# Gated-delta-rule triangular inverse: T at each doubling level obtained by transposing U instead of a separate dT product, with step list, fills and drain table adapted

A Trainium2 kernel in raw Bass, reviewed for correctness before it was run.

## The reference

~~~python
import jax, jax.numpy as jnp
from jax import lax
import numpy as np
D_MODEL = 2048
BATCH = 1
SEQ = 256
DEPTH = 1
CHUNK = 64
EPS = 1e-6
A_HEADS = 8
A_DK = 128
A_DV = 128
A_CONV = 4
A_QK = A_HEADS * A_DK
A_V = A_HEADS * A_DV
B_HEADS = 4
B_DK = 128
B_DV = 256
B_GATE_RANK = 16
B_GATE_NORM = 16.0
B_QK = B_HEADS * B_DK
B_V = B_HEADS * B_DV
N_GROUPS = 4
EXP_PER_GROUP = 8
N_EXPERTS = N_GROUPS * EXP_PER_GROUP
TOPK_IN_GROUP = 2
D_FF_EXPERT = 512
ROW_BLOCK = 128
IN_SPLITS = (A_QK, A_QK, A_V, A_V, A_HEADS, A_HEADS,
             B_QK, B_QK, B_V, B_V, B_GATE_RANK, D_MODEL, D_MODEL)
IN_COLS = 2 * A_QK + 2 * A_V + 2 * A_HEADS + 2 * B_QK + 2 * B_V + B_GATE_RANK + 2 * D_MODEL
kernel_name = "hybrid_gdn_gla_hiermoe_block"
def _rmsnorm(x, w):
    xf = x.astype(jnp.float32)
    y = xf * lax.rsqrt(jnp.mean(xf * xf, axis=-1, keepdims=True) + EPS)
    return (y * w.astype(jnp.float32)).astype(x.dtype)
def _l2norm(x):
    xf = x.astype(jnp.float32)
    return xf * lax.rsqrt(jnp.sum(xf * xf, axis=-1, keepdims=True) + EPS)
def _split_cols(z):
    idx, acc = [], 0
    for s in IN_SPLITS[:-1]:
        acc += s
        idx.append(acc)
    return jnp.split(z, idx, axis=-1)
def _heads(t, n):
    b, s, _ = t.shape
    return t.reshape(b, s, n, -1).transpose(0, 2, 1, 3)
def _causal_depthwise_conv(x, w):
    k, c = w.shape
    return lax.conv_general_dilated(
        x, w[:, None, :].astype(x.dtype), window_strides=(1,), padding=[(k - 1, 0)],
        dimension_numbers=("NWC", "WIO", "NWC"), feature_group_count=c)
def _gated_delta_rule(q, k, v, beta, g):
    bsz, nh, s, dk = q.shape
    dv = v.shape[-1]
    n, c = s // CHUNK, CHUNK
    f32 = jnp.float32
    q = q.astype(f32).reshape(bsz, nh, n, c, dk) * (dk ** -0.5)
    k = k.astype(f32).reshape(bsz, nh, n, c, dk)
    v = v.astype(f32).reshape(bsz, nh, n, c, dv)
    beta = beta.astype(f32).reshape(bsz, nh, n, c)
    gc = jnp.cumsum(g.astype(f32).reshape(bsz, nh, n, c), axis=-1)
    causal = jnp.tril(jnp.ones((c, c), bool))
    strict = jnp.tril(jnp.ones((c, c), bool), -1)
    decay = jnp.exp(jnp.where(causal, gc[..., :, None] - gc[..., None, :], -jnp.inf))
    kb = k * beta[..., None]
    a_strict = jnp.where(strict, jnp.einsum("bhnid,bhnjd->bhnij", kb, k) * decay, 0.0)
    eye = jnp.eye(c, dtype=f32)
    t_mat = lax.linalg.triangular_solve(eye + a_strict, jnp.broadcast_to(eye, a_strict.shape),
                                        left_side=True, lower=True)
    u = jnp.einsum("bhnij,bhnjd->bhnid", t_mat, v * beta[..., None])
    w = jnp.einsum("bhnij,bhnjd->bhnid", t_mat, kb * jnp.exp(gc)[..., None])
    qk = jnp.einsum("bhnid,bhnjd->bhnij", q, k) * decay
    q_dec = q * jnp.exp(gc)[..., None]
    g_last = gc[..., -1]
    k_dec = k * jnp.exp(g_last[..., None] - gc)[..., None]
    def step(state, xs):
        u_n, w_n, qk_n, qd_n, kd_n, gl_n = xs
        v_new = u_n - jnp.einsum("bhid,bhde->bhie", w_n, state)
        o = jnp.einsum("bhid,bhde->bhie", qd_n, state) + jnp.einsum("bhij,bhje->bhie", qk_n, v_new)
        state = state * jnp.exp(gl_n)[..., None, None] + jnp.einsum("bhid,bhie->bhde", kd_n, v_new)
        return state, o
    xs = tuple(jnp.moveaxis(t, 2, 0) for t in (u, w, qk, q_dec, k_dec, g_last))
    _, o = lax.scan(step, jnp.zeros((bsz, nh, dk, dv), f32), xs)
    return jnp.moveaxis(o, 0, 2).reshape(bsz, nh, s, dv)
def _gla_chunked(q, k, v, gk):
    bsz, nh, s, dk = q.shape
    dv = v.shape[-1]
    n, c = s // CHUNK, CHUNK
    f32 = jnp.float32
    def chunks(t, d):
        return jnp.moveaxis(t.astype(f32).reshape(bsz, nh, n, c, d), 2, 0)
    qs = chunks(q, dk) * (dk ** -0.5)
    ks = chunks(k, dk)
    vs = chunks(v, dv)
    bs = jnp.cumsum(chunks(gk, dk), axis=-2)
    causal = jnp.tril(jnp.ones((c, c), bool))[:, :, None]
    def step(state, xs):
        q_n, k_n, v_n, b_n = xs
        dmat = jnp.exp(jnp.where(causal, b_n[..., :, None, :] - b_n[..., None, :, :], -jnp.inf))
        attn = jnp.sum(q_n[..., :, None, :] * k_n[..., None, :, :] * dmat, axis=-1)
        o = jnp.einsum("bhij,bhje->bhie", attn, v_n) + jnp.einsum("bhid,bhde->bhie", q_n * jnp.exp(b_n), state)
        b_last = b_n[..., -1, :]
        state = state * jnp.exp(b_last)[..., None] + jnp.einsum(
            "bhid,bhie->bhde", k_n * jnp.exp(b_last[..., None, :] - b_n), v_n)
        return state, o
    _, o = lax.scan(step, jnp.zeros((bsz, nh, dk, dv), f32), (qs, ks, vs, bs))
    return jnp.moveaxis(o, 0, 2).reshape(bsz, nh, s, dv)
def _hier_moe(h, w_rg, b_rg, w_re, b_re, w1, w3, w2):
    bsz, s, d = h.shape
    t = bsz * s
    ht = h.reshape(t, d)
    lg = (ht @ w_rg).astype(jnp.float32) + b_rg.astype(jnp.float32)
    pg = jax.nn.softmax(lg, axis=-1)
    p_top, g_idx = lax.top_k(pg, 1)
    le = jnp.einsum("td,dge->tge", ht, w_re).astype(jnp.float32) + b_re.astype(jnp.float32)
    le_sel = jnp.take_along_axis(le, jnp.broadcast_to(g_idx[:, :, None], (t, 1, EXP_PER_GROUP)), axis=1)[:, 0]
    l2, e_idx = lax.top_k(le_sel, TOPK_IN_GROUP)
    gate = jax.nn.softmax(l2, axis=-1) * p_top
    expert = g_idx * EXP_PER_GROUP + e_idx
    n_assign = t * TOPK_IN_GROUP
    e_flat = expert.reshape(-1)
    tok_flat = jnp.repeat(jnp.arange(t, dtype=jnp.int32), TOPK_IN_GROUP)
    w_flat = gate.reshape(-1).astype(h.dtype)
    order = jnp.argsort(e_flat)
    e_s, tok_s, w_s = e_flat[order], tok_flat[order], w_flat[order]
    counts = jnp.bincount(e_flat, length=N_EXPERTS)
    start = jnp.cumsum(counts) - counts
    padded = (counts + ROW_BLOCK - 1) // ROW_BLOCK * ROW_BLOCK
    pad_end = jnp.cumsum(padded)
    pad_start = pad_end - padded
    dest = pad_start[e_s] + jnp.arange(n_assign) - start[e_s]
    n_rows = ((n_assign + ROW_BLOCK - 1) // ROW_BLOCK + N_EXPERTS) * ROW_BLOCK
    row_tok = jnp.zeros((n_rows,), jnp.int32).at[dest].set(tok_s)
    row_w = jnp.zeros((n_rows,), h.dtype).at[dest].set(w_s)
    n_blk = n_rows // ROW_BLOCK
    blk_exp = jnp.minimum(jnp.searchsorted(pad_end, jnp.arange(n_blk) * ROW_BLOCK, side="right"),
                          N_EXPERTS - 1)
    xs = ht[row_tok].reshape(n_blk, ROW_BLOCK, d)
    def expert_rows(args):
        xb, e = args
        return (jax.nn.silu(xb @ w1[e]) * (xb @ w3[e])) @ w2[e]
    yb = lax.map(expert_rows, (xs, blk_exp)).reshape(n_rows, d)
    out = jnp.zeros((t, d), h.dtype).at[row_tok].add(yb * row_w[:, None])
    return out.reshape(bsz, s, d)
def _layer(x, norm_mix, w_in, conv_a, a_log, dt_bias, a_norm, w_gk2, b_gk, b_norm,
           w_oa, w_ob, w_out, norm_ffn, w_rg, b_rg, w_re, b_re, w1, w3, w2):
    bsz, s, _ = x.shape
    h = _rmsnorm(x, norm_mix)
    z = h @ w_in
    aq, ak, av, az, abeta, aalpha, bq, bk, bv, bg, blr, mix_a, mix_b = _split_cols(z)
    qkv = jax.nn.silu(_causal_depthwise_conv(jnp.concatenate([aq, ak, av], axis=-1), conv_a))
    aq, ak, av = jnp.split(qkv, [A_QK, 2 * A_QK], axis=-1)
    beta = jax.nn.sigmoid(abeta.astype(jnp.float32)).transpose(0, 2, 1)
    g = (-jnp.exp(a_log.astype(jnp.float32))
         * jax.nn.softplus(aalpha.astype(jnp.float32) + dt_bias.astype(jnp.float32))).transpose(0, 2, 1)
    oa = _gated_delta_rule(_l2norm(_heads(aq, A_HEADS)), _l2norm(_heads(ak, A_HEADS)),
                           _heads(av, A_HEADS), beta, g).astype(x.dtype)
    oa = _rmsnorm(oa.transpose(0, 2, 1, 3), a_norm) * jax.nn.silu(az.reshape(bsz, s, A_HEADS, A_DV))
    ya = oa.reshape(bsz, s, A_V) @ w_oa
    gk = jax.nn.log_sigmoid((blr @ w_gk2 + b_gk).astype(jnp.float32)) / B_GATE_NORM
    ob = _gla_chunked(_heads(bq, B_HEADS), _heads(bk, B_HEADS), _heads(bv, B_HEADS),
                      _heads(gk, B_HEADS)).astype(x.dtype)
    ob = _rmsnorm(ob.transpose(0, 2, 1, 3), b_norm) * jax.nn.silu(bg.reshape(bsz, s, B_HEADS, B_DV))
    yb = ob.reshape(bsz, s, B_V) @ w_ob
    x = x + (jax.nn.sigmoid(mix_a) * ya + jax.nn.sigmoid(mix_b) * yb) @ w_out
    x = x + _hier_moe(_rmsnorm(x, norm_ffn), w_rg, b_rg, w_re, b_re, w1, w3, w2)
    return x
def setup_inputs(seed: int = 0) -> dict:
    key = jax.random.key(seed)
    ks = jax.random.split(key, 24)
    L, D = DEPTH, D_MODEL
    nrm = jax.random.normal
    dt = jnp.exp(jax.random.uniform(ks[4], (L, A_HEADS)) * (jnp.log(0.1) - jnp.log(0.001)) + jnp.log(0.001))
    return {
        "x": nrm(ks[0], (BATCH, SEQ, D), jnp.float32),
        "norm_mix": 1.0 + 0.01 * nrm(ks[1], (L, D)),
        "w_in": nrm(ks[2], (L, D, IN_COLS)) * D ** -0.5,
        "conv_a": nrm(ks[3], (L, A_CONV, 2 * A_QK + A_V)) * A_CONV ** -0.5,
        "a_log": jnp.log(jax.random.uniform(ks[5], (L, A_HEADS), minval=1.0, maxval=16.0)),
        "dt_bias": dt + jnp.log(-jnp.expm1(-dt)),
        "a_norm": 1.0 + 0.01 * nrm(ks[6], (L, A_DV)),
        "w_gk2": nrm(ks[7], (L, B_GATE_RANK, B_QK)) * B_GATE_RANK ** -0.5,
        "b_gk": 0.1 * nrm(ks[8], (L, B_QK)),
        "b_norm": 1.0 + 0.01 * nrm(ks[9], (L, B_DV)),
        "w_oa": nrm(ks[10], (L, A_V, D)) * A_V ** -0.5,
        "w_ob": nrm(ks[11], (L, B_V, D)) * B_V ** -0.5,
        "w_out": nrm(ks[12], (L, D, D)) * D ** -0.5,
        "norm_ffn": 1.0 + 0.01 * nrm(ks[13], (L, D)),
        "w_rg": nrm(ks[14], (L, D, N_GROUPS)) * D ** -0.5,
        "b_rg": 0.01 * nrm(ks[15], (L, N_GROUPS)),
        "w_re": nrm(ks[16], (L, D, N_GROUPS, EXP_PER_GROUP)) * D ** -0.5,
        "b_re": 0.01 * nrm(ks[17], (L, N_GROUPS, EXP_PER_GROUP)),
        "w1": nrm(ks[18], (L, N_EXPERTS, D, D_FF_EXPERT)) * D ** -0.5,
        "w3": nrm(ks[19], (L, N_EXPERTS, D, D_FF_EXPERT)) * D ** -0.5,
        "w2": nrm(ks[20], (L, N_EXPERTS, D_FF_EXPERT, D)) * D_FF_EXPERT ** -0.5,
        "norm_final": 1.0 + 0.01 * nrm(ks[21], (D,)),
    }
def reference(x, norm_mix, w_in, conv_a, a_log, dt_bias, a_norm, w_gk2, b_gk, b_norm,
              w_oa, w_ob, w_out, norm_ffn, w_rg, b_rg, w_re, b_re, w1, w3, w2, norm_final):
    for l in range(DEPTH):
        x = _layer(x, norm_mix[l], w_in[l], conv_a[l], a_log[l], dt_bias[l], a_norm[l], w_gk2[l],
                   b_gk[l], b_norm[l], w_oa[l], w_ob[l], w_out[l], norm_ffn[l], w_rg[l], b_rg[l],
                   w_re[l], b_re[l], w1[l], w3[l], w2[l])
    return _rmsnorm(x, norm_final)
_drawn_inputs = setup_inputs
def setup_inputs(seed=0):
    import zlib
    import numpy as np
    out = dict(_drawn_inputs(seed))
    spreads = {}
    factors = {'norm_mix': 3.005,
     'a_norm': 8.0,
     'b_norm': 4.419,
     'norm_ffn': 3.853,
     'b_rg': 64.0,
     'b_re': 39.336,
     'norm_final': 30.522}
    for name, (base, spread) in spreads.items():
        noise = np.random.default_rng([zlib.crc32(name.encode()), seed]).standard_normal(out[name].shape)
        drawn = base * np.exp(spread * noise) if base else spread * noise
        out[name] = __import__('jax').numpy.asarray(drawn.astype(out[name].dtype))
    for name, factor in factors.items():
        out[name] = (out[name] * factor).astype(out[name].dtype)
    return out
~~~

## The kernel before

This version passed the check below.

Parts that the change does not touch are left out, as marked.

~~~python
from contextlib import ExitStack
import concourse.bass as bass
from concourse import mybir
F32 = mybir.dt.float32
F32R = mybir.dt.float32r
I32 = mybir.dt.int32
ALU = mybir.AluOpType
ACT = mybir.ActivationFunctionType
AX = mybir.AxisListType
P = 128
D = 2048
SEQ = 256
NM = SEQ // P
KT = D // P
CB = 512
NC = D // CB
HT = KT // 2
SLOT = HT * CB
CT = 4
CHUNK = CT * CB
HALF = D // 2
BCH = KT // CT
EPS = 1e-6
A_HEADS, A_D, TAPS = 8, 128, 4
B_HEADS, B_DK, B_DV, RANK = 4, 128, 256, 16
GATE_NORM = 16.0
GH = 4
NG = A_HEADS // GH
GU = GH * NM
QSCALE = float(A_D) ** -0.5
AQ = A_HEADS * A_D
BQK, BV = B_HEADS * B_DK, B_HEADS * B_DV
C_AQ, C_AK, C_AV, C_AZ = 0, AQ, 2 * AQ, 3 * AQ
C_BETA = 4 * AQ
C_BQ = C_BETA + 2 * A_HEADS
C_BK = C_BQ + BQK
C_BV = C_BK + BQK
C_BG = C_BV + BV
C_LR = C_BG + BV
C_MA = C_LR + RANK
C_MB = C_MA + D
NSM = 2 * A_HEADS + RANK
LEVELS = [1 << i for i in range(7)]
GROUPS, EPG = 4, 8
NE = GROUPS * EPG
FF = 512
FT = FF // P
CAP = 64
PAIRS = NE // 2
NEG = -3.0e38
SMALL = 16 * 12
PRE = 2
BLOCKS = ([("gla", i, C_BQ + CB * i) for i in range(6)]
          + [("gdn0", i, c) for i, c in enumerate((C_AQ, C_AK, C_AV, C_AZ))]
          + [("gdn1", i, c + CB) for i, c in enumerate((C_AQ, C_AK, C_AV))]
          + [("gateB", i, C_MB + CB * i) for i in range(PRE)]
          + [("gdn1", 3, C_AZ + CB)]
          + [("gateA", i, C_MA + CB * i) for i in range(NC)])
RING_A = 4
NSPLIT = 3
RAW_M = 3
RING_M = 16
MS = CT * CB
PER_PAIR = 24
UNROLL = 2
EARLY_SLOTS = 10
GLA_STEPS = (["small", "cw", "smallT", "blrT", "gc", "gkT", "bqT", "bkT", "lv_eye"]
             + [f"lv{b}" for b in LEVELS] + ["kd", "bS", "bo0", "bo1", "obT0", "obT1"])
GDN_STEPS = (["zqT", "zkT", "zvT", "gcb", "ssq", "ktok", "vtok", "khT", "A", "PT", "Y1"]
             + [f"{w}{b}" for b in LEVELS[1:-1] for w in ("Y", "dU", "dT")]
             + ["Y64", "dU64", "wT", "u0", "S", "v1", "oi", "o", "oaT"])
STEPS = GLA_STEPS + [f"{s}.{g}" for g in range(NG) for s in GDN_STEPS]
FIRST_BLOCKS = 2
SPAN_BLOCKS = [7, 4 + PRE, 1 + NC]
SPANS = [
    {"small": 1, "smallT": 0, "cw": 1, "blrT": 2, "gc": 1, "gkT": 4, "bkT": 2, "lv_eye": 2, "lv1": 2, "lv2": 1,
     "lv4": 2, "lv8": 1, "lv16": 2, "lv32": 1, "lv64": 2, "kd": 1, "bo1": 3},
] + [
    {f"{k}.0": v for k, v in
     {"gcb": 9, "ssq": 2, "vtok": 1, "khT": 1, "PT": 1, "dT2": 1, "dT4": 1, "dT8": 1, "dT16": 1, "dT32": 1,
      "dU64": 1, "wT": 1, "o": 3}.items()},
    {f"{k}.1": v for k, v in
     {"gcb": 8, "ssq": 1, "vtok": 1, "khT": 1, "PT": 0, "dT2": 1, "dT4": 1, "dT8": 1, "dT16": 1, "dT32": 1,
      "dU64": 1, "wT": 1, "o": 2}.items()},
]
def fillers():
    out = {s: [] for s in STEPS}
    q = FIRST_BLOCKS * BCH
    for span, blocks in zip(SPANS, SPAN_BLOCKS):
        assert sum(span.values()) == blocks * BCH, span
        for s in STEPS:
            n = span.get(s, 0)
            out[s] = out[s] + list(range(q, q + n))
            q += n
    assert q == len(BLOCKS) * BCH
    return out
FILL = fillers()
def build(nc, x, norm_mix, w_in, conv_a, a_log, dt_bias, a_norm, w_gk2, b_gk, b_norm, w_oa, w_ob, w_out,
          norm_ffn, w_rg, b_rg, w_re, b_re, w1, w3, w2, norm_final, y):
    x_v = x[0].rearrange("(m p) d -> p m d", p=P)
    y_v = y[0].rearrange("(m p) d -> p m d", p=P)
    win_v = w_in[0].rearrange("(p k) n -> p k n", k=KT)
    wout_v = w_out[0].rearrange("(k p) n -> p k n", p=P)
    woa_v = w_oa[0].rearrange("(k p) n -> p k n", p=P)
    wob_v = w_ob[0].rearrange("(k p) n -> p k n", p=P)
    w1_v = w1[0].rearrange("e (p k) f -> e p (k f)", k=KT)
    w3_v = w3[0].rearrange("e (p k) f -> e p (k f)", k=KT)
    w2_v = w2[0].rearrange("e (p t) n -> e p (t n)", t=FT)
    w2_h = w2[0].rearrange("e (p t) n -> e p t n", t=FT)
    with ExitStack() as ctx:
        semaphores = {}
        def sem(name):
            if name not in semaphores:
                semaphores[name] = ctx.enter_context(nc.semaphore(name))
            return semaphores[name]
        FREE = 53200
        ARENA = nc.sbuf_base + (-nc.sbuf_base) % 32
        arena = ctx.enter_context(nc.sbuf_tensor("arena", [P, FREE], F32))
        rounds_i = ctx.enter_context(nc.sbuf_tensor("rounds_i", [P, 2], I32))
# ... lines 120 to 128 left out
        OAB = H1 + KT * SEQ
        oaT_f, at = cut(OAB, A_HEADS * SEQ)
        obT_f, at = cut(at, A_HEADS * SEQ)
        oaT = oaT_f.rearrange("p (k t) -> p k t", k=A_HEADS)
        obT = obT_f.rearrange("p (k t) -> p k t", k=A_HEADS)
        RM = at
        MIX = 6 * NM * CB + 12840 + 4 * NM * CB
        RA = RM + MIX
# ... lines 137 to 150 left out
        at = consts
        ident, at = cut(at, P)
        upT, at = cut(at, P)
        ones, at = cut(at, P)
        iota, at = cut(at, CAP)
        MASKS = at
        mask = {}
        for b in LEVELS:
            mask[b], at = cut(at, P)
        wsm, at = cut(at, KT * (GROUPS + NE))
# ... lines 161 to 201 left out
        TEMPS = at
        LAST = RM + MIX - 4 * NM * CB
# ... lines 204 to 206 left out
        names = {}
        def temps(base, sizes):
            at = base
            for n, s in sizes:
                names[n], at = cut(at, s)
# ... lines 212 to 217 left out
        temps(TEMPS, [("zT0", zpad), ("zT1", zpad), ("zT2", zpad), ("kbg", 1024), ("kdec", 512), ("nwT", 512),
                      ("aS", 512), ("gB", 1024), ("Dm", 1024), ("DT", 1024), ("L1", 1024), ("U", 1024), ("T", 1024),
                      ("Y", 1024)])
        names["inter"] = names["nwT"]
        convw = arena[0:TAPS, TEMPS:TEMPS + 3 * AQ]
        T_ = names
        def zsl(which, i):
            if which == "gateA":
                return gateA[:, :, i * CB:(i + 1) * CB]
            if which == "gateB":
                which, i = "gla", 4 + i
            base = {"gla": Z1, "gdn0": Z0, "gdn1": Z1}[which]
            return base[:, i * NM * CB:(i + 1) * NM * CB].rearrange("p (m n) -> p m n", m=NM)
        at = RM + EARLY_SLOTS * MS
        x1c = []
# ... lines 233 to 260 left out
        at = MASKS
        rt = {}
        for n, s in [("l", NM * (GROUPS + NE)), ("gm", NM), ("m1", 8), ("d", 8), ("ed", 8), ("den", 2), ("eqg", 8),
                     ("cumg", 8), ("fg", 8), ("restart_g", 8), ("restart_e", 64), ("eq1", 64), ("cum1", 64), ("f1", 64),
                     ("ls2", 64), ("m2", 8), ("eq2", 64), ("cum2", 64), ("f2", 64), ("dm", 8), ("e2", 8), ("s2", 8),
                     ("r2", 8), ("w1", 8), ("w2", 8), ("wa", 64), ("mx", 1), ("c1", 1), ("c2", 1), ("c3", 1),
                     ("ssq4", NM * (NC + 1))]:
            rt[n], at = cut(at, s)
        assert at <= MASKS + len(LEVELS) * P, at
        ssq4 = rt["ssq4"].rearrange("p (m c) -> p m c", m=NM)
        o_hi = [split_tensor(f"o{b}_hi", TEMPS + 4096 * i, 2048) for i, b in enumerate("ab")]
        o_lo = [split_tensor(f"o{b}_lo", TEMPS + 4096 * i + 2048, 2048) for i, b in enumerate("ab")]
        MRG = TEMPS + 8192
        tb = arena[:, MRG:MRG + NM * CB].rearrange("p (m n) -> p m n", m=NM)
        tyb = arena[:, MRG + 1024:MRG + 2048].rearrange("p (m n) -> p m n", m=NM)
        psum = ctx.enter_context(nc.psum_tensor("psum", [P, 8 * CB], F32))
        def bank(i, n=CB):
            return psum[:, i * CB:i * CB + n]
        def pair(step):
            return psum[:, (4 + 2 * (STEPS.index(step) % 2)) * CB:(4 + 2 * (STEPS.index(step) % 2)) * CB + 2 * CB]
        def drained(step):
            base, _, g = step.partition(".")
            g = int(g or 0)
            if base[0] == "Y" and base != "Y1":
                return "Y", 2 * (g * 6 + LEVELS.index(int(base[1:])))
            if base in ("Y1",) or base[:2] == "dU":
                return "U", g * 7 + (1 if base == "Y1" else LEVELS.index(int(base[2:])) + 1)
            if base[:2] == "dT":
                return "T", g * 6 + LEVELS.index(int(base[2:])) + 1
            if base[:2] == "lv":
                return "attn_tmp", (1 if base == "lv_eye" else LEVELS.index(int(base[2:])) + 2)
            alias = {"small": "small_t", "smallT": "zs", "o": "a_o", "bo0": "b_o", "bo1": "b_o", "obT0": "obT", "obT1": "obT",
                     "ssq": "ssqk", "S": "a_S", "kd": "kdtok", "gc": "gate_cols", "oi": "inter", "gkT": "gkx"}
            n = {"bo1": 2, "obT1": 2, "gc": 2}.get(base, 1)
            return alias.get(base, base), g + n
        def full(step):
            i = STEPS.index(step)
            return f"pair{i % 2}_full", i // 2 + 1
        def wait(eng, what):
            eng.wait_ge(sem(what[0]), what[1])
        U3 = "p (u t) -> p u t"
        def units(t, u=GU):
            return t.rearrange(U3, u=u)
        block = ctx.enter_context(nc.Block())
        CH_MIX = BCH * len(BLOCKS)
        MERGE, at_chunk = [], CH_MIX
        for c in list(range(PRE, NC)) + list(range(PRE)):
            a_at = at_chunk + (BCH if c >= PRE else 0)
            b_at = a_at + A_HEADS // CT
            at_chunk = b_at + A_HEADS // CT
            MERGE.append((c, a_at, b_at, at_chunk))
        CH_MERGE = at_chunk
        CHUNKS = CH_MERGE + BCH * NC
        def chunks_before(i):
            return FIRST_BLOCKS * BCH + sum(len(FILL[s]) for s in STEPS[:i])
# ... lines 316 to 418 left out
        def _(pool):
# ... lines 420 to 428 left out
            nc.gpsimd.affine_select(out=ident, in_=ident, compare_op=ALU.not_equal, fill=1.0, base=0,
                                    pattern=[[-1, P]], channel_multiplier=1).then_inc(sem("ident"), 1)
            link(nc.gpsimd.affine_select(out=upT, in_=upT, compare_op=ALU.is_ge, fill=0.0, base=0,
                                         pattern=[[1, P]], channel_multiplier=-1))
# ... lines 433 to 475 left out
            nc.gpsimd.tensor_tensor(rmf[:, 0:8], rms[:, 0:8], pw[:, 0:8], ALU.pow).then_inc(sem("b_rf"), 1)
            wait(pool, ("attn", len(LEVELS)))
            masks(upper=False)
            for g in range(NG):
# ... lines 480 to 504 left out
                for i, b in list(enumerate(LEVELS))[1:]:
                    if i >= 2:
                        wait(pool, full(f"Y{LEVELS[i - 2]}.{g}"))
                        if i == 2:
                            wait(pool, ("T", g * 6 + 1))
# ... lines 510 to 570 left out
        def _(act):
# ... lines 572 to 576 left out
            def evac(b):
# ... lines 578 to 583 left out
                if which == "gateA" and i == 0:
                    wait(act, ("oaT", 1))
                dst = zsl(which, i)
                for m in range(NM):
# ... lines 588 to 674 left out
            for g in range(NG):
# ... lines 676 to 706 left out
                result("khT" + s)
                nc.scalar.activation(T_["zT1"][:, 0:1024], pair("khT" + s), ACT.Copy).then_inc(sem("khT"), 1)
                for i, b in enumerate(LEVELS[1:]):
                    sp_.before(f"Y{b}" + s)
# ... lines 711 to 718 left out
                nc.scalar.activation(T_["nwT"], pair("wT" + s)[:, 0:512], ACT.Copy, scale=-1.0)\
                    .then_inc(sem("wT"), 1)
                result("u0" + s)
                vn = units(T_["T"])
                nc.scalar.activation(T_["T"][:, 0:512], pair("u0" + s)[:, 0:512], ACT.Copy).then_inc(sem("u0"), 1)
                result("S" + s)
                nc.scalar.activation(T_["aS"], pair("S" + s)[:, 0:512], ACT.Copy).then_inc(sem("a_S"), 1)
                result("v1" + s)
                nc.scalar.activation(T_["T"][:, 512:1024], pair("v1" + s)[:, 0:512], ACT.Copy).then_inc(sem("v1"), 1)
                nc.scalar.activation(T_["L1"], Zb[:, 3 * 1024:4 * 1024], ACT.Tanh, scale=0.5).then_inc(sem("tz"), 1)
                sp_.before("o" + s)
# ... lines 730 to 732 left out
            sp_.follow(CH_MIX)
            wait(act, ("oaT", NG))
            for i, o in enumerate((oaT_f, obT_f)):
                nc.scalar.activation(o_hi[i], o, ACT.Copy).then_inc(sem("o_hi"), 1)
# ... lines 737 to 835 left out
        def _(dve):
# ... lines 837 to 867 left out
            result("cw")
            nc.vector.tensor_copy(cw, pair("cw")[:, 0:96]).then_inc(sem("cw"), 1)
            dve.wait_ge(sem("small_in"), SMALL)
            wait(dve, ("zs", 1))
# ... lines 872 to 882 left out
            link(nc.vector.tensor_copy(gcol, pair("gc")[:, 0:half16]))
            tt(gdif, pair("gc")[:, half16:2 * half16], gcol, ALU.subtract).then_inc(sem("gate_cols"), 1)
            wait(dve, ("eg", 1))
            tt(beg, beta, eg, ALU.mult)
# ... lines 887 to 900 left out
            result("bkT")
            nc.vector.tensor_copy(T_["bkT"], pair("bkT")).then_inc(sem("bkT"), 1)
            result("lv_eye")
            tt(units(T_["attn"]), units(pair("lv_eye")), ident.unsqueeze(1).to_broadcast([P, GU, P]), ALU.mult)\
# ... lines 905 to 917 left out
            for i, b in enumerate(LEVELS):
# ... lines 919 to 926 left out
                tt(elo, ref, blo, ALU.subtract)
                tt(eup, bup, ref, ALU.subtract).then_inc(sem("bdist"), 1)
                dve.wait_ge(sem("bE"), i + 1)
                if i:
# ... lines 931 to 938 left out
            eu = T_["bE"].rearrange("p (h n t) -> p h n t", h=B_HEADS, n=NM)
            dve.wait_ge(sem("qkm"), len(LEVELS))
            nc.vector.tensor_copy(eu[:, :, 1, :], bu[:, :, 1, :])
            tt(eu[:, :, 0, :], bu[:, :, 0, P - 1:P].to_broadcast([P, B_HEADS, P]), bu[:, :, 0, :], ALU.subtract)\
                .then_inc(sem("edges"), 1)
            dve.wait_ge(sem("bE"), 8)
# ... lines 945 to 955 left out
            dve.wait_ge(sem("b_sq"), 1)
            nc.vector.reduce_sum(rms[:, 0:4], T_["bqT"].rearrange("p (h e) -> p h e", h=B_HEADS), axis=AX.X)
            link(nc.vector.reduce_sum(rms[:, 4:8], T_["bkT"].rearrange("p (h e) -> p h e", h=B_HEADS), axis=AX.X))
            ts(rms[:, 0:8], rms[:, 0:8], 1.0 / B_DV, EPS, ALU.mult, ALU.add).then_inc(sem("b_ms"), 1)
            wait(dve, ("b_rf", 1))
# ... lines 961 to 975 left out
            for g in range(NG):
# ... lines 977 to 985 left out
                if g:
                    result(f"oaT.{g - 1}")
                for i in range(3):
                    nc.vector.memset(zg[i][:, :, 0:TAPS - 1], 0.0)
                result("zkT" + s)
                nc.vector.tensor_copy(zg[1][:, :, TAPS - 1:], pair("zkT" + s).rearrange("p (h t) -> p h t", h=GH))\
                    .then_inc(sem("zkT"), 1)
                result("gcb" + s)
                for what, op, dst in (("Dn", ALU.max, "Dm"), ("DTn", ALU.min, "DT")):
                    link(tt(u4(T_[dst]), u4(pair("gcb" + s)), per_unit(gcol), ALU.subtract))
                    i = ts(T_[dst], T_[dst], 0.0, None, op)
                    i.then_inc(sem(what), 1)
                nc.vector.memset(rms[:, 15:16], 0.0).then_inc(sem("gcb"), 1)
                cwv = cw.rearrange("p (w h k) -> p w h k", w=3, h=A_HEADS)
                for w in range(3):
                    dve.wait_ge(sem("tap0"), 3 * g + w + 1)
                    c4 = c[w].rearrange("p (h t) -> p h t", h=GH)
                    for k in range(1, TAPS):
                        if k < 3:
                            sp_.before("ssq" + s, most=1)
                        for h in range(GH):
                            wk = cwv[:, w, g * GH + h, k:k + 1]
# ... lines 1008 to 1011 left out
                    i.then_inc(sem("conv"), 1)
                for w in range(3):
                    dve.wait_ge(sem("tconv"), 3 * g + w + 1)
                    stt(c[w], T_[f"zT{w}"][:, 0:1024], 1.0, c[w], ALU.add, ALU.mult).then_inc(sem("silu"), 1)
                result("ssq" + s)
                ts(ssqk, pair("ssq" + s)[:, 0:16], 4 * EPS, None, ALU.add).then_inc(sem("ssqk"), 1)
                wait(dve, ("rqk", g + 1))
                result("ktok" + s)
                tt(units(T_["zT0"][:, 0:1024]), units(pair("ktok" + s)),
                   rqk[:, 8:16].unsqueeze(2).to_broadcast([P, GU, P]), ALU.mult).then_inc(sem("ktok"), 1)
                result("vtok" + s)
                tt(u4(T_["zT2"][:, 0:1024]), u4(pair("vtok" + s)), per_unit(bhalf), ALU.mult)\
                    .then_inc(sem("vtok"), 1)
                result("A" + s)
                wait(dve, ("DA", g + 1))
                dve.wait_ge(sem("D1"), g + 1)
                tt(T_["gB"], pair("A" + s), T_["gB"], ALU.mult).then_inc(sem("L_first"), 1)
                tt(T_["Dm"], pair("A" + s), T_["Dm"], ALU.mult).then_inc(sem("A"), 1)
                result("PT" + s)
                wait(dve, ("DTm", g + 1))
                tt(T_["DT"], pair("PT" + s), T_["DT"], ALU.mult).then_inc(sem("PT"), 1)
                idb = ident.unsqueeze(1).to_broadcast([P, GU, P])
                result("Y1" + s)
                dve.wait_ge(sem("L_first"), g + 1)
                stt(units(T_["U"]), units(pair("Y1" + s)), -1.0, idb, ALU.mult, ALU.add).then_inc(sem("U"), 1)
                stt(units(T_["T"]), units(T_["gB"]), -1.0, idb, ALU.mult, ALU.add).then_inc(sem("T"), 1)
                for i, b in enumerate(LEVELS[1:]):
                    result(f"dU{b}" + s)
                    if b != 64:
                        result(f"dT{b}" + s)
                    dve.wait_ge(sem("U"), 7 * g + i + 1)
                    tt(T_["U"], T_["U"], pair(f"dU{b}" + s), ALU.subtract).then_inc(sem("U"), 1)
                    if b != 64:
                        dve.wait_ge(sem("T"), 6 * g + i + 1)
                        tt(T_["T"], T_["T"], pair(f"dT{b}" + s), ALU.subtract).then_inc(sem("T"), 1)
                    sp_.rest()
                result("oi" + s)
                tt(units(T_["inter"], GH), units(pair("oi" + s)[:, 0:512], GH),
                   mh(eg)[:, 1, hs_g].unsqueeze(2).to_broadcast([P, GH, P]), ALU.mult).then_inc(sem("inter"), 1)
                result("o" + s)
                nc.vector.tensor_copy(u4(T_["Y"])[:, :, 0, :], u4(pair("o" + s))[:, :, 0, :])
                dve.wait_ge(sem("inter"), g + 1)
                tt(u4(T_["Y"])[:, :, 1, :], u4(pair("o" + s))[:, :, 1, :], units(T_["inter"], GH), ALU.add)\
                    .then_inc(sem("a_o"), 1)
                dve.wait_ge(sem("tz"), g + 1)
                link(stt(T_["L1"], T_["L1"], 1.0, Zb[:, 3 * 1024:4 * 1024], ALU.add, ALU.mult))
                dve.wait_ge(sem("a_sq"), g + 1)
                nc.vector.reduce_sum(rms[:, 0:8], units(T_["zT1"][:, 0:1024]), axis=AX.X).then_inc(sem("a_ms"), 1)
                wait(dve, ("a_rf", g + 1))
                link(tt(units(T_["Y"]), units(T_["Y"]), rmf[:, 0:8].unsqueeze(2).to_broadcast([P, GU, P]), ALU.mult))
                tt(u4(T_["Y"]), u4(T_["Y"]), T_["L1"].rearrange("p (n h t) -> p h n t", h=GH, n=NM), ALU.mult)\
                    .then_inc(sem("a_out"), 1)
                if g == 0:
                    dve.wait_ge(sem("small_in"), SMALL)
                result("oaT" + s)
                ts(oaT[:, g * GH:(g + 1) * GH, :], pair("oaT" + s).rearrange("p (h t) -> p h t", h=GH), anorm, 0.5,
                   ALU.mult, ALU.mult).then_inc(sem("oaT"), 1)
            sp_.before(STEPS[-1])
            sp_.follow(CH_MIX)
            for i, o in enumerate((oaT_f, obT_f)):
                dve.wait_ge(sem("o_hi"), i + 1)
                tt(o_lo[i], o, o_hi[i].bitcast(F32), ALU.subtract).then_inc(sem("o_lo"), 1)
            def low_columns(j):
                c = MERGE[j][0]
                dve.wait_ge(sem("mTh"), j + 1)
                stt(hTl[:, CT * c:CT * (c + 1), :].rearrange("p k t -> p (k t)"), psum[:, 6 * CB:8 * CB], 0.5,
                    hTh[:, CT * c:CT * (c + 1), :].rearrange("p k t -> p (k t)").bitcast(F32), ALU.mult,
                    ALU.subtract).then_inc(sem("mT"), 1)
            for j, (c, a_at, b_at, end) in enumerate(MERGE):
                cs = slice(c * CB, (c + 1) * CB)
# ... lines 1082 to 1106 left out
            for c in range(NC):
# ... lines 1108 to 1110 left out
                for m in range(NM):
                    if c == 0 and m == 0:
                        dve.wait_ge(sem("x_back"), 16 * NM)
                    tt(x1[:, m, cs], bank(2 * (c % 2) + m), x1[:, m, cs], ALU.add).then_inc(sem("x1"), 1)
            nc.vector.memset(rt["restart_g"], 1.0)
            link(nc.vector.memset(rt["restart_e"], 1.0))
            nc.vector.memset(rt["restart_g"].rearrange("p (m g) -> p m g", m=NM)[:, :, 0:1], 0.0)
            link(nc.vector.memset(rt["restart_e"].rearrange("p (s e) -> p s e", e=EPG)[:, :, 0:1], 0.0))
            dve.wait_ge(sem("sq2"), NM * NC)
            nc.vector.reduce_sum(ss2, ssp.rearrange("p (m c) -> p m c", m=NM), axis=AX.X).then_inc(sem("ss2"), 1)
            dve.wait_ge(sem("small_in"), SMALL)
            dve.wait_ge(sem("logits"), NC)
            R = GROUPS + NE
# ... lines 1124 to 1128 left out
            def over_e(t):
                return m_(t).unsqueeze(3).to_broadcast([P, NM, GROUPS, EPG])
            scan = nc.vector.tensor_tensor_scan
            lg = m_(rt["l"])[:, :, 0:GROUPS]
            le = m_(rt["l"])[:, :, GROUPS:R].rearrange("p m (g e) -> p m g e", g=GROUPS)
# ... lines 1134 to 1136 left out
            link(i)
            nc.vector.reduce_max(rt["gm"], lg, axis=AX.X)
            link(nc.vector.tensor_reduce(m_(rt["m1"]), le, AX.X, ALU.max))
            gm = rt["gm"].unsqueeze(2).to_broadcast([P, NM, GROUPS])
            tt(m_(rt["d"]), lg, gm, ALU.subtract).then_inc(sem("r_diff"), 1)
            tt(m_(rt["eqg"]), lg, gm, ALU.is_equal)
            link(tt(mge(rt["eq1"]), le, over_e(rt["m1"]), ALU.is_equal))
# ... lines 1144 to 1148 left out
            link(nc.vector.tensor_reduce(m_(rt["m2"]), mge(rt["ls2"]), AX.X, ALU.max))
            tt(rt["dm"], rt["m2"], rt["m1"], ALU.subtract).then_inc(sem("r_diff"), 1)
            link(tt(mge(rt["eq2"]), mge(rt["ls2"]), over_e(rt["m2"]), ALU.is_equal))
            link(scan(rt["cum2"], rt["restart_e"], rt["eq2"], 0.0, ALU.mult, ALU.add))
# ... lines 1153 to 1196 left out
            def expert_pair(n, u, more):
# ... lines 1198 to 1205 left out
                for k in range(NC):
# ... lines 1207 to 1212 left out
                    for m in range(NM):
                        dve.wait_ge(sem("cmb"), n * 8 + (2 * k + m + 1))
                        tt(x1[:, m, k * CB:(k + 1) * CB], x1[:, m, k * CB:(k + 1) * CB],
                           bank(base + (2 * k + m) % 4), ALU.add).then_inc(sem("xadd"), 1)
            gathered(0, 0)
            with dve.Fori(0, more_rounds * (PAIRS // UNROLL) + (PAIRS // UNROLL - 1)) as i:
# ... lines 1219 to 1222 left out
            for m in range(NM):
                dve.wait_ge(sem("ss3"), NM * NC - 1 + m)
                nc.vector.reduce_sum(ss2[:, m:m + 1], ssq4[:, m], axis=AX.X).then_inc(sem("dve_end"), 1)
            for m in range(NM):
                wait(dve, ("pool_end", NM + m + 1))
# ... lines 1228 to 1230 left out
        def _(pe):
# ... lines 1232 to 1254 left out
            def fill(step):
                for x in FILL[step]:
                    project(x)
            pe.wait_ge(sem("ident"), 1)
            for m in range(NM):
                pe.wait_ge(sem(f"x_in{m}"), 16)
# ... lines 1261 to 1320 left out
            for u in range(GU):
                sl = slice(u * P, (u + 1) * P)
                i = mm(pair("lv_eye")[:, sl], T_["bkT"][:, sl], T_["bqT"][:, sl], start=True, stop=True)
            done("lv_eye", i)
            fill("lv_eye")
            qm, km = Z1[:, 0:1024], Z1[:, 1024:2048]
            for j, b in enumerate(LEVELS):
                st = f"lv{b}"
                open_pair(st)
                pe.wait_ge(sem("qkm"), j + 1)
                for u in range(GU):
                    sl = slice(u * P, (u + 1) * P)
                    i = mm(pair(st)[:, sl], km[:, sl], qm[:, sl], start=True, stop=True)
                done(st, i)
                fill(st)
            open_pair("kd")
            wait(pe, ("edges", 2))
            for h in range(B_HEADS):
                i = tr(pair("kd")[:, h * P:(h + 1) * P], T_["kdT"][:, h * P:(h + 1) * P], ident)
            done("kd", i)
            fill("kd")
# ... lines 1342 to 1350 left out
            fill("bS")
            wait(pe, ("attn", len(LEVELS)))
            for n in range(NM):
                st = f"bo{n}"
# ... lines 1355 to 1357 left out
                for h in range(B_HEADS):
                    u = h * NM + n
                    sl = slice(u * P, (u + 1) * P)
                    o = pair(st)[:, h * B_DV:(h + 1) * B_DV]
                    i = mm(o, T_["attn"][:, sl], vrow(n, h), start=True, stop=(n == 0))
                    if n:
                        i = mm(o, qm[:, sl], T_["bS"][:, h * B_DV:(h + 1) * B_DV], start=False, stop=True)
                done(st, i)
                fill(st)
            wait(pe, ("b_out", 1))
            for j in range(2):
                st = f"obT{j}"
                open_pair(st)
                for h in range(2):
                    for f in range(2):
                        for n in range(NM):
                            src = T_["bo"][:, n * 1024 + (2 * j + h) * B_DV + f * P:][:, 0:P]
                            i = tr(pair(st)[:, ((h * 2 + f) * NM + n) * P:((h * 2 + f) * NM + n + 1) * P], src, ident)
                done(st, i)
                fill(st)
            for g in range(NG):
# ... lines 1379 to 1383 left out
                def per_u(step, f, us=range(GU)):
# ... lines 1385 to 1387 left out
                    fill(step + s)
                def lvl(step, f):
                    open_pair(step + s)
                    o = pair(step + s)
                    per_u(step, lambda u, sl: f(o, u, sl))
                for j, w in enumerate(("zqT", "zkT", "zvT")):
                    open_pair(w + s)
                    pe.wait_ge(sem("z"), first_block + j + 1)
                    o = pair(w + s)
                    per_u(w, lambda u, sl: tr(o[:, sl], zsl(which, j)[:, u % NM, (u // NM) * P:(u // NM + 1) * P],
                                              ident))
                lvl("gcb", lambda o, u, sl: mm(o[:, sl], mh(gdec)[:, u % NM, g * GH + u // NM:g * GH + u // NM + 1]
                                               .to_broadcast([P, P]), upT, start=True, stop=True))
                open_pair("ssq" + s)
                pe.wait_ge(sem("sq"), 2 * g + 2)
                o = pair("ssq" + s)
                for j in range(2):
                    for u in range(GU):
                        i = mm(o[:, 8 * j + u:8 * j + u + 1], T_[f"zT{j}"][:, u * P:(u + 1) * P], ones[:, 0:1],
                               start=True, stop=True)
                done("ssq" + s, i)
                fill("ssq" + s)
                lvl("ktok", lambda o, u, sl: tr(o[:, sl], c[1][:, sl], ident))
                pe.wait_ge(sem("silu"), 3 * g + 3)
                lvl("vtok", lambda o, u, sl: tr(o[:, sl], c[2][:, sl], ident))
                lvl("khT", lambda o, u, sl: tr(o[:, sl], T_["zT0"][:, sl], ident))
                wait(pe, ("khT", g + 1))
                kh = T_["zT1"]
                lvl("A", lambda o, u, sl: mm(o[:, sl], kh[:, sl], kh[:, sl], start=True, stop=True))
                lvl("PT", lambda o, u, sl: mm(o[:, sl], kh[:, sl], c[0][:, sl], start=True, stop=True))
                pe.wait_ge(sem("L_first"), g + 1)
                lvl("Y1", lambda o, u, sl: mm(o[:, sl], T_["gB"][:, sl], ident, start=True, stop=True))
                for j, b in enumerate(LEVELS[1:]):
                    L = T_["gB"] if (j + 1) % 2 == 0 else T_["L1"]
                    pe.wait_ge(sem("L"), 6 * g + j + 1)
                    pe.wait_ge(sem("U"), 7 * g + j + 1)
                    def level_y(o, u, sl):
                        i = mm(o[:, sl], L[:, sl], T_["U"][:, sl], start=True, stop=True)
                        if u == GU // 2 - 1:
                            i.then_inc(sem("Y_half"), 1)
                        return i
                    def level_du(o, u, sl):
                        if u % (GU // 2) == 0:
                            pe.wait_ge(sem("Y"), 2 * (6 * g + j) + u // (GU // 2) + 1)
                        return mm(o[:, sl], T_["T"][:, sl], T_["Y"][:, sl], start=True, stop=True)
                    lvl(f"Y{b}", level_y)
                    pe.wait_ge(sem("T"), 6 * g + j + 1)
                    lvl(f"dU{b}", level_du)
                    if b != 64:
                        lvl(f"dT{b}", lambda o, u, sl: mm(o[:, sl], T_["Y"][:, sl], T_["T"][:, sl], start=True,
                                                          stop=True))
                pe.wait_ge(sem("U"), 7 * g + 7)
                pe.wait_ge(sem("k_scaled"), g + 1)
                kb = T_["kbg"]
                def per_head(step, f):
                    open_pair(step + s)
                    o = pair(step + s)
                    for h in range(GH):
                        i = f(o[:, h * P:(h + 1) * P], slice(h * P, (h + 1) * P), slice((2 * h) * P, (2 * h + 1) * P),
                              slice((2 * h + 1) * P, (2 * h + 2) * P))
                    done(step + s, i)
                    fill(step + s)
                v = T_["zT2"]
                per_head("wT", lambda o, hh, u0, u1: mm(o, kb[:, u1], T_["U"][:, u1], start=True, stop=True))
                per_head("u0", lambda o, hh, u0, u1: mm(o, T_["U"][:, u0], v[:, u0], start=True, stop=True))
                wait(pe, ("u0", g + 1))
                per_head("S", lambda o, hh, u0, u1: mm(o, T_["kdec"][:, hh], T_["T"][:, hh], start=True, stop=True))
                wait(pe, ("a_S", g + 1))
                wait(pe, ("wT", g + 1))
                def v1(o, hh, u0, u1):
                    mm(o, T_["U"][:, u1], v[:, u1], start=True, stop=False)
                    return mm(o, T_["nwT"][:, hh], T_["aS"][:, hh], start=False, stop=True)
                per_head("v1", v1)
                per_head("oi", lambda o, hh, u0, u1: mm(o, c[0][:, u1], T_["aS"][:, hh], start=True, stop=True))
                wait(pe, ("v1", g + 1))
                wait(pe, ("PT", g + 1))
                lvl("o", lambda o, u, sl: mm(o[:, sl], T_["DT"][:, sl],
                                             T_["T"][:, (u % NM) * 512 + (u // NM) * P:][:, 0:P], start=True,
                                             stop=True))
                wait(pe, ("a_out", g + 1))
                lvl("oaT", lambda o, u, sl: tr(o[:, sl], T_["Y"][:, sl], ident))
            x = CH_MIX
            wait(pe, ("oaT", NG))
            pe.wait_ge(sem("z"), len(BLOCKS))
            oh = [t.rearrange("p (k t) -> p k t", k=A_HEADS) for t in o_hi]
            ol = [t.rearrange("p (k t) -> p k t", k=A_HEADS) for t in o_lo]
            def transpose_merged(j):
# ... lines 1475 to 1478 left out
                for k in range(CT):
                    for m in range(NM):
                        i = tr(bank(6 + k // 2)[:, ((k % 2) * NM + m) * P:((k % 2) * NM + m + 1) * P],
                               gateA[:, m, (CT * c + k) * P:(CT * c + k + 1) * P], ident)
                i.then_inc(sem("mTp"), 1)
            for j, (c, *_) in enumerate(MERGE):
# ... lines 1485 to 1501 left out
            R = GROUPS + NE
            wr = wsm.rearrange("p (k c) -> p k c", k=KT)
            def transpose_x1(c):
# ... lines 1505 to 1509 left out
                for k in range(CT):
                    for m in range(NM):
                        i = tr(bank(4 + k // 2)[:, ((k % 2) * NM + m) * P:((k % 2) * NM + m + 1) * P],
                               x1[:, m, (CT * c + k) * P:(CT * c + k + 1) * P], ident)
                i.then_inc(sem("x1Tp"), 1)
            def route(c):
# ... lines 1516 to 1669 left out
_INS = ["x", "norm_mix", "w_in", "conv_a", "a_log", "dt_bias", "a_norm", "w_gk2", "b_gk", "b_norm", "w_oa", "w_ob",
        "w_out", "norm_ffn", "w_rg", "b_rg", "w_re", "b_re", "w1", "w3", "w2", "norm_final"]
def kernel(**inputs):
# ... lines 1673 to 1678 left out
    for name in _INS:
        a = _np.ascontiguousarray(inputs[name])
        arrays[f"in_{name}"] = a
        args.append(nc.dram_tensor(f"in_{name}", a.shape, _mybir.dt.from_np(a.dtype), kind="ExternalInput").ap())
    args.append(nc.dram_tensor("out_y", (1, SEQ, D), _mybir.dt.float32, kind="ExternalOutput").ap())
# ... lines 1684 to 1687 left out
~~~

## The change

The doubling inverse keeps U and its transpose T, and previously updated both at each level from 2 to 32 with separate products. This version drops the `dT` matmuls and DVE subtractions. From level 4 on, the PE transposes the current U into PSUM (`Tt{b}`) and the DVE copies it into T. `Y1` also becomes a PE transpose rather than a product with the identity, and the step names, the projection fills and the PSUM-pair drain lookup follow the new schedule.

~~~diff
--- before.py
+++ after.py
@@ -66,22 +66,22 @@
 EARLY_SLOTS = 10
 GLA_STEPS = (["small", "cw", "smallT", "blrT", "gc", "gkT", "bqT", "bkT", "lv_eye"]
              + [f"lv{b}" for b in LEVELS] + ["kd", "bS", "bo0", "bo1", "obT0", "obT1"])
 GDN_STEPS = (["zqT", "zkT", "zvT", "gcb", "ssq", "ktok", "vtok", "khT", "A", "PT", "Y1"]
-             + [f"{w}{b}" for b in LEVELS[1:-1] for w in ("Y", "dU", "dT")]
-             + ["Y64", "dU64", "wT", "u0", "S", "v1", "oi", "o", "oaT"])
+             + [f"{w}{b}" for b in LEVELS[1:] for w in ("Tt", "Y", "dU") if b > 2 or w != "Tt"]
+             + ["wT", "u0", "S", "v1", "oi", "o", "oaT"])
 STEPS = GLA_STEPS + [f"{s}.{g}" for g in range(NG) for s in GDN_STEPS]
 FIRST_BLOCKS = 2
 SPAN_BLOCKS = [7, 4 + PRE, 1 + NC]
 SPANS = [
     {"small": 1, "smallT": 0, "cw": 1, "blrT": 2, "gc": 1, "gkT": 4, "bkT": 2, "lv_eye": 2, "lv1": 2, "lv2": 1,
      "lv4": 2, "lv8": 1, "lv16": 2, "lv32": 1, "lv64": 2, "kd": 1, "bo1": 3},
 ] + [
     {f"{k}.0": v for k, v in
-     {"gcb": 9, "ssq": 2, "vtok": 1, "khT": 1, "PT": 1, "dT2": 1, "dT4": 1, "dT8": 1, "dT16": 1, "dT32": 1,
+     {"gcb": 9, "ssq": 2, "vtok": 1, "khT": 1, "PT": 1, "dU2": 1, "dU4": 1, "dU8": 1, "dU16": 1, "dU32": 1,
       "dU64": 1, "wT": 1, "o": 3}.items()},
     {f"{k}.1": v for k, v in
-     {"gcb": 8, "ssq": 1, "vtok": 1, "khT": 1, "PT": 0, "dT2": 1, "dT4": 1, "dT8": 1, "dT16": 1, "dT32": 1,
+     {"gcb": 8, "ssq": 1, "vtok": 1, "khT": 1, "PT": 0, "dU2": 1, "dU4": 1, "dU8": 1, "dU16": 1, "dU32": 1,
       "dU64": 1, "wT": 1, "o": 2}.items()},
 ]
 def fillers():
     out = {s: [] for s in STEPS}
@@ -284,9 +284,9 @@
             if base[0] == "Y" and base != "Y1":
                 return "Y", 2 * (g * 6 + LEVELS.index(int(base[1:])))
             if base in ("Y1",) or base[:2] == "dU":
                 return "U", g * 7 + (1 if base == "Y1" else LEVELS.index(int(base[2:])) + 1)
-            if base[:2] == "dT":
+            if base[:2] == "Tt":
                 return "T", g * 6 + LEVELS.index(int(base[2:])) + 1
             if base[:2] == "lv":
                 return "attn_tmp", (1 if base == "lv_eye" else LEVELS.index(int(base[2:])) + 2)
             alias = {"small": "small_t", "smallT": "zs", "o": "a_o", "bo0": "b_o", "bo1": "b_o", "obT0": "obT", "obT1": "obT",
@@ -1035,16 +1035,15 @@
                 dve.wait_ge(sem("L_first"), g + 1)
                 stt(units(T_["U"]), units(pair("Y1" + s)), -1.0, idb, ALU.mult, ALU.add).then_inc(sem("U"), 1)
                 stt(units(T_["T"]), units(T_["gB"]), -1.0, idb, ALU.mult, ALU.add).then_inc(sem("T"), 1)
                 for i, b in enumerate(LEVELS[1:]):
+                    if i:
+                        result(f"Tt{b}" + s)
+                        dve.wait_ge(sem("T"), 6 * g + i)
+                        nc.vector.tensor_copy(T_["T"], pair(f"Tt{b}" + s)).then_inc(sem("T"), 1)
                     result(f"dU{b}" + s)
-                    if b != 64:
-                        result(f"dT{b}" + s)
                     dve.wait_ge(sem("U"), 7 * g + i + 1)
                     tt(T_["U"], T_["U"], pair(f"dU{b}" + s), ALU.subtract).then_inc(sem("U"), 1)
-                    if b != 64:
-                        dve.wait_ge(sem("T"), 6 * g + i + 1)
-                        tt(T_["T"], T_["T"], pair(f"dT{b}" + s), ALU.subtract).then_inc(sem("T"), 1)
                     sp_.rest()
                 result("oi" + s)
                 tt(units(T_["inter"], GH), units(pair("oi" + s)[:, 0:512], GH),
                    mh(eg)[:, 1, hs_g].unsqueeze(2).to_broadcast([P, GH, P]), ALU.mult).then_inc(sem("inter"), 1)
@@ -1415,9 +1414,9 @@
                 kh = T_["zT1"]
                 lvl("A", lambda o, u, sl: mm(o[:, sl], kh[:, sl], kh[:, sl], start=True, stop=True))
                 lvl("PT", lambda o, u, sl: mm(o[:, sl], kh[:, sl], c[0][:, sl], start=True, stop=True))
                 pe.wait_ge(sem("L_first"), g + 1)
-                lvl("Y1", lambda o, u, sl: mm(o[:, sl], T_["gB"][:, sl], ident, start=True, stop=True))
+                lvl("Y1", lambda o, u, sl: tr(o[:, sl], T_["gB"][:, sl], ident))
                 for j, b in enumerate(LEVELS[1:]):
                     L = T_["gB"] if (j + 1) % 2 == 0 else T_["L1"]
                     pe.wait_ge(sem("L"), 6 * g + j + 1)
                     pe.wait_ge(sem("U"), 7 * g + j + 1)
@@ -1429,14 +1428,13 @@
                     def level_du(o, u, sl):
                         if u % (GU // 2) == 0:
                             pe.wait_ge(sem("Y"), 2 * (6 * g + j) + u // (GU // 2) + 1)
                         return mm(o[:, sl], T_["T"][:, sl], T_["Y"][:, sl], start=True, stop=True)
+                    if j:
+                        lvl(f"Tt{b}", lambda o, u, sl: tr(o[:, sl], T_["U"][:, sl], ident))
                     lvl(f"Y{b}", level_y)
                     pe.wait_ge(sem("T"), 6 * g + j + 1)
                     lvl(f"dU{b}", level_du)
-                    if b != 64:
-                        lvl(f"dT{b}", lambda o, u, sl: mm(o[:, sl], T_["Y"][:, sl], T_["T"][:, sl], start=True,
-                                                          stop=True))
                 pe.wait_ge(sem("U"), 7 * g + 7)
                 pe.wait_ge(sem("k_scaled"), g + 1)
                 kb = T_["kbg"]
                 def per_head(step, f):
~~~

## The check

The check is the build for the chip, then a run in the instruction-level simulator with its race detector on. The run must end, and the outputs must be finite and agree with the reference within bounds. The ways it can end:

A. it passes
B. a data race: two accesses to the same memory (SBUF, PSUM or DRAM) that nothing orders, a PSUM bank conflict among them
C. a semaphore race: a wait that different increments can meet, or an increment or clear that is not ordered with a wait and can change what the wait sees
D. deadlock or hang: instructions wait on each other for ever, whether the build finds the cycle, the simulator stops, or the run times out
E. NaN or inf turns up in an output or on the way
F. wrong values: finite, but they differ from the reference by more than the check allows
G. a read of memory that was never written or still holds another tile's data, or an access out of bounds
H. the build refuses the kernel: no space, an operand or instruction that the hardware rules do not allow, or a check of the builder such as low-precision accumulation
I. the chip stops the program with an error

## The review, before the run

**Step list and PSUM pairs.** GLA has 22 steps. GDN keeps 35 per group: 11, then `Y2 dU2`, then five triples `Tt Y dU`, then 7. `Tt4` takes the old position of `dT2`, and so on up to `Tt64` in place of `dT32`. Pair parity and every `full()` count therefore stay the same. For group 0: `Y1` 32, `Y2` 33, `dU2` 34, `Tt4` 35, `Y4` 36, `dU4` 37.

**Fills.** The new keys `dU2`…`dU32` exist in STEPS. Group 0 sums to 24 = 6·4 and group 1 to 20 = 5·4, so the asserts hold.

**Algebra.** U is the transpose of T at each level, so copying the transpose of U after the `dU{b/2}` subtraction gives the right T for level b. `tr` of `gB` equals the old `mm(gB, ident)`. All of these are fp32 views of the arena, and `tr` is already used this way. Safe.

**T buffer.** The DVE overwrites T after `result(f"Tt{b}" + s)`. The PE issues that step after the previous `dU`, the last reader of the old T. The PE reads T only after `pe.wait_ge(sem("T"), 6 * g + j + 1)`. Safe.

**U buffer.** `Tt{b}` and `Y{b}` read U after `pe.wait_ge(sem("U"), 7 * g + j + 1)`. The DVE rewrites U only after `dU{b}` is full, which follows both readers. Safe.

**Y buffer.** It now has one reader per level, `dU`, which precedes the next level's `Y`. Safe.

**Increments of `T`, per group.** The `stt` that forms T from `gB` gives one. The copy under `if i:` gives one for each of b = 4, 8, 16, 32, 64. The total is 6:

- after the `stt`: 6g+1
- after `Tt4`: 6g+2
- after `Tt8`: 6g+3
- after `Tt64`: 6g+6

The explicit waits agree: the DVE waits for 6g+i before copy i, and the PE waits for 6g+2 before `dU4`.

**Drain table.** `drained(step)` names the count that shows a pair's evacuation. For `dU2` it gives U ≥ 7g+2, exactly the count after that subtraction. For the old `dT2`, `LEVELS.index(2) + 1` gave 2, also exact. The branch now reads `if base[:2] == "Tt":` but still returns `g * 6 + LEVELS.index(int(base[2:])) + 1`. The label moved up one level while the formula stayed. `LEVELS.index(4)` is 2, so `drained("Tt4.0")` is T ≥ 3, while the `Tt4` copy leaves T at 2. Every `Tt` entry is one too high. `Tt64` in group 0 asks for 7, which no increment of that group reaches.

**Who uses it.** The body of `open_pair` is not shown. With two PSUM pairs alternating by step index, it must wait for the drain of the step two before. `lvl("dU4")` calls `open_pair("dU4.0")`, whose predecessor on the pair is step 35, `Tt4.0`. The PE then waits for T ≥ 3 with T at 2. The third increment is the `Tt8` copy. On the DVE it comes after `result("dU4.0")`, and the PE issues the `Tt8` transposes only after `dU4`. So the PE waits for the DVE's next T, and the DVE waits for `dU4` from the PE. Nothing else shown increments `T`, and the old total of 1 + 5 matched the old table, so no hidden increment is likely. ACT and Pool then stall behind the next `Y` levels.

**What could come earlier.** Hidden lines might still name a `dT` step, which would fail in `STEPS.index` at build. The ACT and Pool level loops shown refer only to `Y` steps. No unordered access appears before `dU4.0`.

**Least trusted place:** the `Tt` branch of `drained`. The count should be `g * 6 + LEVELS.index(b)`.

Chances: A 3%, B 1%, C 1%, D 92%, E 0.5%, F 1%, G 0.5%, H 1%, I 0%.

Forecast: D.

## The result

The version deadlocked.

~~~text
DeadlockException: Deadlock detected!
simulate(): machine quiescent with 22 timeline(s) still parked — deadlock:
  core 0 I-1023: parked on SemWait { wait: SyncWait { sync_type: semaphore, id: 134, ant_name: Some("pair1_full"), wait_mode: sem_ge_imm, wait_value: Some(20), wait_reg: None }, receive_overhead_ns: 35 }
  core 0 I-1025: parked on DeviceAcquire { device: Engine { engine: Pool, component: WAIT_STAGE }, role: OTHER, parts: DeviceParts { mask: 65535, mode: 0 } }
  core 0 I-1027: parked on DeviceAcquire { device: Engine { engine: Pool, component: WAIT_STAGE }, role: OTHER, parts: DeviceParts { mask: 65535, mode: 0 } }
  core 0 I-1029: parked on DeviceAcquire { device: Engine { engine: Pool, component: WAIT_STAGE }, role: OTHER, parts: DeviceParts { mask: 65535, mode: 0 } }
  core 0 I-1031: parked on DeviceAcquire { device: Engine { engine: Pool, component: WAIT_STAGE }, role: OTHER, parts: DeviceParts { mask: 65535, mode: 0 } }
  core 0 I-1033: parked on DeviceAcquire { device: Engine { engine: Pool, component: WAIT_STAGE }, role: OTHER, parts: DeviceParts { mask: 65535, mode: 0 } }
  core 0 I-1035: parked on DeviceAcquire { device: Engine { engine: Pool, component: WAIT_STAGE }, role: OTHER, parts: DeviceParts { mask: 65535, mode: 0 } }
  core 0 I-1037: parked on DeviceAcquire { device: Engine { engine: Pool, component: WAIT_STAGE }, role: OTHER, parts: DeviceParts { mask: 65535, mode: 0 } }
  core 0 I-1039: parked on DeviceAcquire { device: Engine { engine: Pool, component: WAIT_STAGE }, role: OTHER, parts: DeviceParts { mask: 65535, mode: 0 } }
  core 0 I-1047: parked on DeviceAcquire { device: Engine { engine: Pool, component: ISSUE_QUEUE }, role: OTHER, parts: DeviceParts { mask: 65535, mode: 0 } }
  core 0 I-1516: parked on SemWait { wait: SyncWait { sync_type: semaphore, id: 107, ant_name: Some("chunk"), wait_mode: sem_ge_imm, wait_value: Some(52), wait_reg: None }, receive_overhead_ns: 8 }
  core 0 I-1518: parked on DeviceAcquire { device: Engine { engine: Activation, component: WAIT_STAGE }, role: OTHER, parts: DeviceParts { mask: 65535, mode: 0 } }
  core 0 I-1519: parked on DeviceAcquire { device: Engine { engine: Activation, component: WAIT_STAGE }, role: OTHER, parts: DeviceParts { mask: 65535, mode: 0 } }
  core 0 I-1521: parked on DeviceAcquire { device: Engine { engine: Activation, component: WAIT_STAGE }, role: OTHER, parts: DeviceParts { mask: 65535, mode: 0 } }
  core 0 I-1523: parked on DeviceAcquire { device: Engine { engine: Activation, component: WAIT_
~~~

## The repair

A later version passed the same check. Against the failing version:

~~~diff
--- before.py
+++ after.py
@@ -280,19 +280,19 @@
             return psum[:, (4 + 2 * (STEPS.index(step) % 2)) * CB:(4 + 2 * (STEPS.index(step) % 2)) * CB + 2 * CB]
         def drained(step):
             base, _, g = step.partition(".")
             g = int(g or 0)
             if base[0] == "Y" and base != "Y1":
                 return "Y", 2 * (g * 6 + LEVELS.index(int(base[1:])))
             if base in ("Y1",) or base[:2] == "dU":
                 return "U", g * 7 + (1 if base == "Y1" else LEVELS.index(int(base[2:])) + 1)
             if base[:2] == "Tt":
-                return "T", g * 6 + LEVELS.index(int(base[2:])) + 1
+                return "T", g * 6 + LEVELS.index(int(base[2:]))
             if base[:2] == "lv":
                 return "attn_tmp", (1 if base == "lv_eye" else LEVELS.index(int(base[2:])) + 2)
             alias = {"small": "small_t", "smallT": "zs", "o": "a_o", "bo0": "b_o", "bo1": "b_o", "obT0": "obT", "obT1": "obT",
                      "ssq": "ssqk", "S": "a_S", "kd": "kdtok", "gc": "gate_cols", "oi": "inter", "gkT": "gkx"}
             n = {"bo1": 2, "obT1": 2, "gc": 2}.get(base, 1)
             return alias.get(base, base), g + n
         def full(step):
             i = STEPS.index(step)
             return f"pair{i % 2}_full", i // 2 + 1
~~~

## Why

**The fault.** `drained(step)` gives the semaphore count that shows a step's PSUM pair has been emptied. For the new steps it returns `g * 6 + LEVELS.index(int(base[2:])) + 1`. That formula belonged to `dT{b}`, whose subtraction came at the end of level b. For `dT2` it gave T ≥ 2, which was exact. `Tt{b}` is instead drained at the start of level b, by the copy under `if i:`, so the same number is reached with a label one level higher. `drained("Tt4.0")` asks for T ≥ 3, while the copy that empties `Tt4.0` raises T from 1 to 2.

**Step numbers.** GLA has 22 steps, so in group 0 `Y1` is 32, `Y2` 33, `dU2` 34, `Tt4` 35, `Y4` 36, `dU4` 37, `Tt8` 38 and `Y8` 39. `dU4.0` takes the PSUM pair that `Tt4.0` used.

**Code order.** On the PE, `lvl("Tt4")`, `lvl("Y4")` and `lvl("dU4")` come in that order, and the `Tt8` transposes follow in the next trip. On the DVE, the `Tt4` copy (T becomes 2) is followed by `result("dU4.0")`, the U subtraction, `result("Tt8.0")` and then the copy that would make T 3.

**The cycle.** The PE reaches `open_pair` for `dU4.0` and waits for T ≥ 3. The DVE stands at `result("dU4.0")`, ahead of that third increment, and waits for the PE to finish `dU4.0`. Neither can move.

**The tool's message fits.** `pair1_full` with value 20 is step 39, since 39 // 2 + 1 = 20 and 39 is odd. That is `Y8.0`. Pool's `wait(pool, full(f"Y{LEVELS[i - 2]}.{g}"))` asks for it at i = 5. Having come that far, Pool has already passed the wait for `Y4.0` at i = 4.

A wait on `chunk` for 52 is also parked, with Activation instructions held behind it. Eight chunks come before the first span, 28 in it, and then 9 + 2 + 1 + 1 + 1 + 1 = 15 through `dU2.0`, which makes 51. If each projected chunk counts one, the 52nd is the single fill of `dU4.0`. So the PE finished `Y4.0` and did not finish the fill of `dU4.0`. Pool and Activation are downstream of the cycle.

**The repair.** It changes one line, to `return "T", g * 6 + LEVELS.index(int(base[2:]))`. `Tt4.0` now asks for 2, and `Tt64` in group g asks for 6g + 6, the group's last increment. Each is the count left by the copy that reads that pair. The wait can be met, and it still keeps the PE from overwriting the pair before the copy is done. This cures the fault; it does not merely silence the check.

**Not involved.** The reordered step list, the renamed fills, `Y1` as a transpose, the T copy with its `6 * g + i` wait, and the dropped `dT` products all stand unchanged in the version that passed.

**Not settled.** The body of `open_pair` is left out above, and the message is cut off before any PE or DVE line. That `open_pair` waits on `drained` of the step two before is inferred from the alternating pairs, from where the parked waits stop, and from the one-line repair.

## On a chip

Yes: the PE and the DVE would wait on each other in the same way, because the count asked for can never be reached from where the DVE stands. The Trainium skill's page "Debugging Trainium Hangs" lists unsatisfiable semaphore waits as a cause of kernel hangs, and such a run ends in an execution timeout; no chip run is shown.

## The review in hindsight

The review was right in cause, place and letter. The deciding step was to write out the value of T after each increment (6g+1 after the `stt`, 6g+2 after `Tt4`) and set it beside what `drained` returns: "`drained("Tt4.0")` is T ≥ 3, while the `Tt4` copy leaves T at 2". Comparing with the old entry, where `dT2` gave exactly 2, showed that the label had moved while the formula had not. It then named the waiter, `dU4.0`, through the pair parity, and it marked the `open_pair` step as inferred.

One detail is loose. "ACT and Pool then stall behind the next `Y` levels" fits Pool, which is parked on `Y8.0`. The Activation instructions are held behind a `chunk` wait for 52, which the fill of `dU4.0` would meet if each projected chunk counts one. `SPANS` gave the place of that fill before any run. The verdict does not depend on it.

## What to carry to other kernels

When a step is renamed or moved within a loop trip, recompute each table entry that turns its name into a semaphore count. Write down the semaphore's value after each increment and compare it with what the table returns for the first and last label. An entry one too high can become a deadlock when the next increment depends on the step that waits; here the explicit waits beside the code were all correct, and only the lookup was wrong.
